# A change to a kernel

A Trainium2 kernel in Tile. Each change is traced through the code before it is run; then its result is given, and at the end why.

## The inputs

From the reference program:

~~~python
D_MODEL = 1024
BATCH = 1
SEQ = 256
DEPTH = 1
CHUNK = 64
Q_BLOCK = 128
MLA_HEADS = 8
Q_LORA = 384
KV_LORA = 256
NOPE_DIM = 64
ROPE_DIM = 32
V_DIM = 64
ROPE_THETA = 10000.0
POOL_WIDTH = 512
POOL_WINDOWS = (2, 4, 8, 16)
N_POOL_GROUPS = len(POOL_WINDOWS)
POOL_GROUP_DIM = POOL_WIDTH // N_POOL_GROUPS
MEM_LEN = 256
MEM_HEADS = 4
MEM_HEAD_DIM = D_MODEL // MEM_HEADS
N_GROUPS = 4
EXPERTS_PER_GROUP = 8
N_EXPERTS = N_GROUPS * EXPERTS_PER_GROUP
EXPERT_FF = 256
TOP_K = 2
EPS = 1e-6
IN_SPLITS = tuple(int(v) for v in np.cumsum([Q_LORA, KV_LORA, ROPE_DIM, POOL_WIDTH, D_MODEL]))
IN_COLS = Q_LORA + KV_LORA + ROPE_DIM + POOL_WIDTH + 2 * D_MODEL
DEPTH_2 = 2
GRID_W = 64
HEAD_DIM = 64
A_Q_HEADS = 8
A_KV_HEADS = 2
A_GROUP = A_Q_HEADS // A_KV_HEADS
B_HEADS = 4
B_V_DIM = 2 * HEAD_DIM
A_WIDTH = A_Q_HEADS * HEAD_DIM
B_WIDTH = B_HEADS * B_V_DIM
A_Q_COLS = A_Q_HEADS * HEAD_DIM
A_KV_COLS = A_KV_HEADS * HEAD_DIM
B_QK_COLS = 2 * B_HEADS * HEAD_DIM
N_BRANCH = 2
def setup_inputs(seed=0):
    out = dict(first_inputs(seed))
    for name, value in second_inputs(seed + 1).items():
        if name != "x":
            out[name + "_2"] = value
    return out
def setup_inputs(seed=0):
    import zlib
    import numpy as np
    out = dict(_drawn_inputs(seed))
    spreads = {}
    factors = {'mix_norm_g': 4.214,
     'q_norm_g': 8.0,
     'kv_norm_g': 7.362,
     'xattn_norm_g': 8.0,
     'mem_norm_g': 7.152,
     'b_router_group': 8.0,
     'b_router_expert': 4.045,
     'final_norm_g': 3.037,
     'ada_b_2': 4.83,
     'norm_g_2': 7.346,
     'qk_g_2': 8.0,
     'lam_p_2': 3.19,
     'subln_g_2': 38.707,
     'b_gate_2': 51.074,
     'final_g_2': 8.304}
    for name, (base, spread) in spreads.items():
        noise = np.random.default_rng([zlib.crc32(name.encode()), seed]).standard_normal(out[name].shape)
        drawn = base * np.exp(spread * noise) if base else spread * noise
        out[name] = __import__('jax').numpy.asarray(drawn.astype(out[name].dtype))
    for name, factor in factors.items():
        out[name] = (out[name] * factor).astype(out[name].dtype)
    return out
~~~

## The kernel

This version passes the check below. Parts that the changes do not touch are left out, as marked.

~~~python
import math
from contextlib import ExitStack
import numpy as np
import concourse.bass as bass
import concourse.tile as tile
from concourse import mybir
from concourse.bass import ds
F32 = mybir.dt.float32
F32R = mybir.dt.float32r
I32 = mybir.dt.int32
AF = mybir.ActivationFunctionType
ALU = mybir.AluOpType
AX = mybir.AxisListType
PSUM = bass.MemoryType.PSUM
P = 128
D = 1024
S = 256
NT = 2
KD = D // P
# ... lines 20 to 22 left out
FB = 256
NFB = FF // FB
DEPTH2 = 2
CAP = 32
MIX_S4 = 8
MIX_PT = 8
NGRP = 8
EPG = 4
OVER = 3
PIECE = 1024
N_RAW = 4
N_MORE = 11
N_HI = 8
# ... lines 36 to 40 left out
def _constants():
# ... lines 42 to 48 left out
    before = np.broadcast_to(np.tri(8, 8, -1, dtype=np.float32), (P, 8, 8))
# ... lines 50 to 62 left out
    for g, w in enumerate((2, 4, 8, 16)):
        cnt = np.minimum(t + 1, w).astype(np.float32)
        ok = (t[:, None] <= t[None, :]) & (t[:, None] > t[None, :] - w)
# ... lines 66 to 73 left out
    rows = S // 64
    row = np.repeat(np.arange(rows), 64) - rows // 2
# ... lines 76 to 100 left out
_ROWS = [
# ... lines 102 to 120 left out
ROW_OFF, NROW = _offsets([(n, w) for n, w, _ in _ROWS])
ROW_W = {n: w for n, w, _ in _ROWS}
class Piece:
    __slots__ = ("key", "kind", "n", "src", "off", "raw", "hi", "lo", "tag", "t_load", "t_hi", "place")
    def __init__(self, key, kind, n, src):
        self.key, self.kind, self.n, self.src = key, kind, n, src
        self.off = self.raw = self.hi = self.lo = self.tag = None
        self.t_load = self.t_hi = -LAG
# ... lines 129 to 131 left out
        raw = self.place[0][0] if self.tag is None else self.raw
        return raw[:, i * 512:(i + 1) * 512]
class Stream:
    def __init__(self, K, order):
        self.K = K
        self.rec = order is None
        self.order = [] if order is None else order
        self.pos = self.i_dma = self.i_hi = self.i_lo = self.clock = 0
        self.live = {"raw": 0, "hi": 0, "lo": 0, "more": 0}
        self.cap = {"raw": N_RAW, "hi": N_HI, "lo": N_HI, "more": N_MORE}
        self.more = None
        self.more_end = -1
        self.hold = self.hold_hi = math.inf
        self.extra = []
        self.deferred = []
        self.ada_done = {}
    def _load(self, p, tag):
        K = self.K
# ... lines 150 to 163 left out
    def _hi(self, p):
        K = self.K
        self.live["hi"] += 1
        p.t_hi = self.clock
        p.hi = K.wpool.tile([P, PIECE], F32R, name="whi", tag="hi", bufs=N_HI)
        for sl in self._halves(p):
            K.nc.scalar.activation(p.hi[:, sl], p.raw[:, sl], AF.Copy)
    def _lo(self, p):
        K = self.K
        self.live["lo"] += 1
        p.lo = K.wpool.tile([P, PIECE], F32R, name="wlo", tag="lo", bufs=N_HI)
        for sl in self._halves(p):
            K.nc.vector.tensor_sub(p.lo[:, sl], p.raw[:, sl], p.hi[:, sl].bitcast(F32))
        self.live[p.tag] -= 1
        p.raw = None
# ... lines 179 to 181 left out
        order, live, cap = self.order, self.live, dict(self.cap, raw=raw)
# ... lines 183 to 271 left out
    def _ada(self, p):
        _, l, m, i = p.key
        self.K.ada_piece(l, m, i, p.raw)
        self.live[p.tag] -= 1
        p.raw = None
# ... lines 277 to 294 left out
def plan(order):
# ... lines 296 to 306 left out
    at = []
# ... lines 308 to 318 left out
    for x, n in enumerate(ADA_N):
        lo, hi = first + phase.index(x) + (12 if x == 0 else 0), first + len(phase) - phase[::-1].index(x)
# ... lines 321 to 328 left out
        at[i] = (cap, at[i][1])
# ... lines 330 to 339 left out
class Kernel:
    def __init__(self, ctx, tc, aps, order):
        self.tc, self.nc, self.a = tc, tc.nc, aps
        self.ctx = ctx
        e = ctx.enter_context
        self.cpool = e(tc.tile_pool(name="cpool", bufs=1))
        self.wpool = e(tc.tile_pool(name="wpool", bufs=1))
        self.dram = e(tc.tile_pool(name="dram", bufs=1, space=bass.MemoryType.DRAM))
        self.psum = e(tc.tile_pool(name="psum", bufs=1, space=PSUM))
        self.S = Stream(self, order)
        self._filler, self._filled = [], 0
        self._later = []
# ... lines 352 to 357 left out
    def ct(self, shape, dt=F32, name="c", tag=None, bufs=1):
        return self.cpool.tile(shape, dt, name=name, tag=tag or name, bufs=bufs)
    def ps(self, tag, name="ps"):
        bufs = {"acc": 4, "mm": 2, "tr": 2}[tag]
        return self.psum.tile([P, 512], F32, name=name, tag=tag, bufs=bufs)
    def load(self, dst, src):
        self.tc.keep_in_program_order(self.nc.scalar.dma_start(dst, src))
    def row(self, dst, name, off=0, n=None, pin=True):
        n = ROW_W[name] if n is None else n
        r = self.a["rows"]
        (self.load if pin else self.nc.scalar.dma_start)(dst, bass.AP(tensor=r.tensor, offset=r.offset + ROW_OFF[name] + off,
                                              ap=[[0, P], [1, n]]))
# ... lines 370 to 377 left out
    def tr(self, out, in_):
        k = in_.shape[0]
        self.nc.tensor.transpose(out, in_, self.ident[:k, :k])
    def rsqrt(self, y, v, t, scale, n=1):
        V = self.nc.vector
# ... lines 383 to 398 left out
    def warm(self, n, after=None, tag="mm"):
# ... lines 400 to 410 left out
        return self.cpool.tile([P, 16], F32, name=name, tag="small", bufs=24)[:, :n]
    def ss(self, dst, src, scale=1.0):
# ... lines 413 to 415 left out
        return self.cpool.tile([P, 16], F32, name="stat", tag="small", bufs=24)
    def rstd(self, st, width, two=True):
        V = self.nc.vector
# ... lines 419 to 424 left out
    def split_T(self, hi, lo, src, gain=None):
        A, V = self.nc.scalar, self.nc.vector
# ... lines 427 to 432 left out
    def transpose_split(self, hi, lo, src, kts, t, k0=0):
        for b in range(0, kts, 4):
            n = min(4, kts - b)
            o = self.ps("tr")
# ... lines 437 to 456 left out
    def dense(self, name, hi, lo, kt, width, src, evac, cb=512, tag="acc", outer=None, mid=None, pre=None, post=None):
# ... lines 458 to 462 left out
        for gi, (blocks, out) in enumerate(groups):
# ... lines 464 to 471 left out
            for si, (t, (b, n, g, gn)) in enumerate(steps):
# ... lines 473 to 480 left out
                for k in range(gn):
                    sk = (slice(None), g + k, slice(t * P, (t + 1) * P))
                    self.mm3(o, hi[sk], lo[sk], p.hi[:, k * n:(k + 1) * n], p.lo[:, k * n:(k + 1) * n],
                             g + k == 0, g + k == kt - 1)
                if last and post is not None and si == len(steps) - 2:
# ... lines 486 to 492 left out
                if gi == 0 and mid is not None and t == 0 and (b, n, g, gn) == parts[-2]:
                    mid()
                self.tick()
                if si < len(steps) - 1:
                    yield False
            yield True
    def run(self, gen):
        for _ in gen:
# ... lines 501 to 512 left out
    def c_load(self, q):
        self.c_row = self.ct([P, D], name="c_row", tag="adaacc", bufs=2)
        c = self.a["c_row"]
        c = bass.AP(tensor=c.tensor, offset=c.offset, ap=[[0, P], [1, D]])
        self.tc.keep_in_program_order(q.dma_start(self.c_row, c))
    def c_silu(self):
        for sl in (slice(0, 512), slice(512, D)):
            self.nc.scalar.activation(self.c_row[:, sl], self.c_row[:, sl], AF.Silu)
    def ada_piece(self, l, m, i, raw):
        if i == 0:
            self.ada_accs[(l, m)] = self.ct([P, KD], name="acolt", tag="acol", bufs=7)
        r = self.ada_accs[(l, m)][:, i:i + 1]
        part = self.small(1, "apart")
        junk = self.ct([P, 512], mybir.dt.bfloat16, name="ajunk")
        for sl, acc, out in ((slice(0, 512), self.gcol("ada_b", (l * 9 + m) * 8 + i), part), (slice(512, D), part, r)):
            self.nc.vector.tensor_tensor_reduce(out=junk, in0=raw[:, sl], in1=self.c_row[:, sl], scale=1.0, scalar=acc,
                                                op0=ALU.mult, op1=ALU.add, accum_out=out)
    def ada_finish(self, l, m):
        nc = self.nc
        r = self.ada_accs.pop((l, m))
        if m % 3 == 1:
            g = self.gcol("norm_g", (l * 3 + m // 3) * 8, 8)
            nc.vector.scalar_tensor_tensor(r, r, 1.0, g, op0=ALU.add, op1=ALU.mult)
        elif m % 3 == 2:
            d = self.dram.tile([D], F32, name="gate", tag="gate", bufs=2)
            col, r = r, self.ct([P, D], name="growt", tag="grow", bufs=3)
            nc.gpsimd.dma_start(d.rearrange("(k p) -> p k", p=P), col)
            nc.gpsimd.dma_start(r, d.unsqueeze(0).to_broadcast([P, D]))
# ... lines 541 to 554 stand in the diff
        r = self.ct([P, D], name="growt", tag="grow", bufs=3)
        self.row(r, name, pin=pin)
        return r
    def build(self):
        nc = self.nc
        a = self.a
        A = nc.scalar
        self.h = [self.ct([P, D], name=f"h{t}") for t in range(NT)]
        self.cst = self.ct([P, 256], name="cst")
        self.ident, self.ones = self.cst[:, 0:128], self.cst[:, 128:256]
        self.cols = self.ct([P, NCOL], name="cols")
        self.xh = self.ct([P, KD, S], F32R, name="xh")
        self.xl = self.ct([P, KD, S], F32R, name="xl")
        self.ada_accs = {}
        self.zero = self.ct([P, P], mybir.dt.bfloat16, name="zero")
# ... lines 570 to 575 left out
        self.S.pump(raw=2)
        nc.sync.dma_start(self.h[1], a["x"][P:2 * P, :])
        A.dma_start(self.ones, a["ones"])
# ... lines 579 to 585 left out
    def phase(self, name):
        return self.tc.tile_pool(name=name, bufs=1, reuse_waits="tile")
    def mixer(self, nrm):
        nc, a = self.nc, self.a
        A, V, T = nc.scalar, nc.vector, nc.tensor
        nxt = None
        with self.phase("mix1") as pool:
            def s4(shape, dt=F32, name="s4"):
                return pool.tile(shape, dt, name=name, tag="s4", bufs=12)
            def pt(shape, name="pt"):
                return pool.tile(shape, F32, name=name, tag="pt", bufs=4)
            kvrow = pt([P, 256], "kvrow")
            qrow = pt([P, 384], "qrow")
            self.row(kvrow, "kv_norm_g")
            self.row(qrow, "q_norm_g")
            pos = self.ct([P, 2], I32, name="pos")
            invf = self.ct([P, 16], name="invf")
            self.load(pos, a["pos"])
            self.load(invf, a["invf"])
            cs = self.ct([P, 2, 2, 16], name="cs")
            rs = nrm.rs
            def tables():
                posf = self.small(2)
                V.tensor_copy(posf, pos)
                ang = self.ct([P, 2, 16], name="ang")
                for t in range(NT):
                    V.tensor_scalar(ang[:, t], invf, posf[:, t: t + 1], None, op0=ALU.mult)
                kk = self.ct([P, 2, 16], name="kk")
# ... lines 614 to 617 left out
                for j, quarter in ((0, 0.25), (1, 0.0)):
                    V.tensor_scalar(kk, ang, float(np.float32(0.5 / math.pi)), quarter, op0=ALU.mult, op1=ALU.add)
                    V.tensor_scalar(kk, kk, 12582912.0, None, op0=ALU.add)
                    V.tensor_scalar(kk, kk, -12582912.0, None, op0=ALU.add)
                    r = cs[:, j]
                    V.scalar_tensor_tensor(r, kk, -float(c1), ang, op0=ALU.mult, op1=ALU.add)
# ... lines 624 to 694 left out
            for gp in range(2):
                o = self.ps("acc")
                for j in range(2):
                    gi = 2 * gp + j
# ... lines 699 to 716 left out
            def pool_y():
                for gp in range(2):
                    o = self.ps("acc")
                    for j in range(2):
                        gi = 2 * gp + j
                        T.matmul(o[:, j * S:(j + 1) * S], lhsT=pw[:, gi, :], rhs=dT[:, gi, :], start=True, stop=True)
                    for j in range(2):
                        gi = 2 * gp + j
# ... lines 725 to 742 left out
                        o = self.ps("tr")
# ... lines 744 to 780 left out
                    o = self.ps("tr")
# ... lines 782 to 791 left out
                ov = self.ps("tr")
# ... lines 793 to 827 left out
    def cross(self, nrm, pool):
        nc, a = self.nc, self.a
        A, V, T = nc.scalar, nc.vector, nc.tensor
        def s8(shape, dt=F32, name="s8"):
            return pool.tile(shape, dt, name=name, tag="s8", bufs=6)
        def pt(shape, name="pt"):
            return pool.tile(shape, F32, name=name, tag="pt", bufs=5)
# ... lines 835 to 840 left out
        rs = nrm.rs
# ... lines 842 to 851 left out
            o = self.ps("tr")
# ... lines 853 to 901 left out
            o = self.ps("tr")
# ... lines 903 to 908 left out
            ov = self.ps("tr")
# ... lines 910 to 920 left out
        nxt.wr = m[:, n:n + KD * 36].rearrange("p (k n) -> p k n", k=KD)
# ... lines 922 to 933 left out
        def xo_get(q, b):
            wo[q, b] = self.S.get(("w_xo", q, b), "S", PIECE,
                                  lambda i: _kp(i["w_xo"][0][q * 256:(q + 1) * 256, b * 512:(b + 1) * 512]))
        def part(t, b, kh, o):
            for q in (2 * kh, 2 * kh + 1):
# ... lines 939 to 941 left out
                for k in range(2):
                    kt = 2 * q + k
                    sk = (slice(None), kt, slice(t * P, (t + 1) * P))
                    sl = slice(k * 512, (k + 1) * 512)
                    self.mm3(o, self.xh[sk], self.xl[sk], p.hi[:, sl], p.lo[:, sl], kt == 0, kt == KD - 1)
                if t == 1:
                    self.S.done(p)
        def oT(hp, t):
            o = self.ps("tr")
# ... lines 951 to 953 left out
            sl = (slice(None), slice(4 * hp, 4 * hp + 4), slice(t * P, (t + 1) * P))
            self.split_T(self.xh[sl], self.xl[sl], o.rearrange("p (k c) -> p k c", k=4))
        p = scores(1, 0)
        oT(0, 0)
        acc = [self.ps("acc", "xo") for _ in range(2)]
# ... lines 959 to 980 left out
    def moe(self, nrm, pool):
        nc, a, S_ = self.nc, self.a, self.S
        A, V, T = nc.scalar, nc.vector, nc.tensor
        E = 32
        def one(shape, dt=F32, name="m", bufs=1):
            return pool.tile(shape, dt, name=name, tag=name, bufs=bufs)
        def x8(shape, dt=F32, name="x8"):
            return pool.tile(shape, dt, name=name, tag="s8", bufs=6)
        def pt(shape, name):
            return pool.tile(shape, F32, name=name, tag="pt", bufs=5)
        cst, wr, br = nrm.cst, nrm.wr, nrm.br
        tri, iota = cst[:, 0:128], cst[:, 128:128 + CAP]
        down = cst[:, 128 + CAP + 256:128 + CAP + 264]
# ... lines 994 to 1013 stand in the diff
        rts = [one([P, 120], name="rt", bufs=2) for _ in range(NT)]
        def route(t):
            lgo = self.ps("mm")
            for b in range(2):
                o = self.ps("tr")
# ... lines 1019 to 1027 stand in the diff
            ex, rank = (w[:, o:o + 32].rearrange("p (g e) -> p g e", g=4) for o in (56, 80 + 8))
            lx = lg[:, 4:36].rearrange("p (g e) -> p g e", g=4)
            cmp = self.ct([P, 512], mybir.dt.bfloat16, name="ajunk")
            ge, gt = (cmp[:, o:o + 256].rearrange("p (g a b) -> p g a b", g=4, a=8) for o in (0, 256))
            V.scalar_tensor_tensor(lg, lgo[:, :36], rs[t], br, op0=ALU.mult, op1=ALU.add)
            mine, other = (lx.unsqueeze(n).to_broadcast([P, 4, 8, 8]) for n in (3, 2))
            V.tensor_tensor(ge, other, mine, op=ALU.is_ge)
            V.tensor_tensor(gt, other, mine, op=ALU.is_gt)
            V.tensor_tensor(ge, ge, before.unsqueeze(1).to_broadcast([P, 4, 8, 8]), op=ALU.mult)
# ... lines 1037 to 1047 left out
            V.tensor_reduce(gm, lx, axis=AX.X, op=ALU.max)
            V.tensor_tensor(ex, lx, gm.unsqueeze(2).to_broadcast([P, 4, 8]), op=ALU.subtract)
            A.activation(ex, ex, AF.Exp)
            V.tensor_tensor(ex, ex, m_t.bitcast(F32), op=ALU.mult)
            V.tensor_reduce(sc[:, 4:5], ex, axis=AX.XY, op=ALU.add)
            V.tensor_tensor(sc[:, 5:6], sc[:, 4:5], sc[:, 2:3], op=ALU.mult)
            V.reciprocal(sc[:, 6:7], sc[:, 5:6])
            V.tensor_scalar(cw[:, t, :E].rearrange("p (g e) -> p g e", g=4), ex, sc[:, 6:7], None, op0=ALU.mult)
            A.activation(cw[:, t, E:], rs[t], AF.Copy)
# ... lines 1057 to 1064 stand in the diff
        total = one([P, 1], name="total")
        def rank(t):
            V.tensor_scalar(off[:, t], msk[:, t].bitcast(F32), -1000.0, 1000.0, op0=ALU.mult, op1=ALU.add)
            o = rko[:, t * E:(t + 1) * E]
            if t:
# ... lines 1070 to 1108 stand in the diff
            es, gs = slice(8 * q, 8 * q + 8), slice(q * 256, (q + 1) * 256)
            def g(t):
                return V.tensor_tensor(G[:, t, es], rk[:, t, es].unsqueeze(2).to_broadcast([P, 8, CAP]),
                                       iota.unsqueeze(1).to_broadcast([P, 8, CAP]), op=ALU.is_equal)
            def mm(o, k2, t):
# ... lines 1114 to 1121 stand in the diff
                if k2 % 2:
                    V.tensor_copy(xv, ov)
                else:
                    A.activation(xv, ov, AF.Copy)
# ... lines 1126 to 1135 stand in the diff
                            ev(o[k2], k2)
                    yield
            else:
                for t in range(NT):
                    g(t)
                for k2 in range(4):
                    o = self.ps("tr")
                    for t in range(NT):
                        mm(o, k2, t)
                    ev(o, k2)
        cws, rss = one([P, NGRP], name="cws"), one([P, NGRP], name="rss")
        cwt = one([P, 2, E], name="cwt")
        def slot_weights(q):
            o = self.ps("tr")
            for j in range(2):
                for t in range(NT):
                    T.matmul(o[:, j * (E + 1):(j + 1) * (E + 1)], lhsT=Gf[:, t, (2 * q + j) * P:(2 * q + j + 1) * P],
                             rhs=cw[:, t], start=(t == 0), stop=(t == 1))
            ov = o[:, :2 * (E + 1)].rearrange("p (j e) -> p j e", j=2)
            js = slice(2 * q, 2 * q + 2)
            V.tensor_copy(rss[:, js].unsqueeze(2), ov[:, :, E:])
            V.tensor_tensor(cwt, ov[:, :, :E], blk[:, js], op=ALU.mult)
# ... lines 1158 to 1161 left out
        GT = x8([P, NGRP, S], F32R, name="GT")
        def g_T(j2):
            o = self.ps("tr")
            for j in range(2):
                for t in range(NT):
                    self.tr(o[:, (2 * j + t) * P:(2 * j + t + 1) * P], Gf[:, t, (2 * j2 + j) * P:(2 * j2 + j + 1) * P])
            A.activation(GT[:, 2 * j2:2 * j2 + 2, :], o.rearrange("p (j s) -> p j s", j=2), AF.Copy)
        acc = [[self.ps("acc", f"macc{t}{b}") for b in range(2)] for t in range(NT)]
        def combine(j, yh, yl, bs=(0, 1), last=False):
            for b in bs:
                for x in range(2 * NT):
                    t, i = (x % 2, x // 2) if last else divmod(x, 2)
                    y = (yh, yl)[i]
                    m = T.matmul(acc[t][b], lhsT=GT[:, j, t * P:(t + 1) * P], rhs=y[:, b * 512:(b + 1) * 512],
                                 start=(j == 0 and i == 0), stop=(j == NGRP - 1 and i == 1))
                    self.last_mm = m.ins
        def src(j, h, kind, k, b=0):
            def f(i):
                out = []
                for e in range(EPG * j + 2 * h, EPG * j + 2 * h + 2):
                    if kind == "gu":
                        out += [i["w_exp_gate"][0, e][k * P:(k + 1) * P], i["w_exp_up"][0, e][k * P:(k + 1) * P]]
                    else:
                        out.append(i["w_exp_down"][0, e][k * P:(k + 1) * P, b * 512:(b + 1) * 512])
                return np.concatenate(out, axis=1)
            return f
        prev = None
        for j in range(NGRP):
            gu = self.ps("mm")
            for k in range(KD):
                for h in range(2):
                    p = S_.get(("gu", j, k, h), "R", PIECE, src(j, h, "gu", k))
                    for e in (2 * h, 2 * h + 1):
                        c = (j % 2) * P + e * CAP
                        T.matmul(gu[e * CAP:(e + 1) * CAP, :], lhsT=xg[j // 2][:, k, c:c + CAP],
                                 rhs=p.half(e % 2), start=(k == 0), stop=(k == KD - 1),
                                 tile_position=(0, e * CAP))
# ... lines 1199 to 1207 stand in the diff
            hid = pt([P, FB], name="hid")
            V.scalar_tensor_tensor(hid, gu[:, FB:], cws[:, j:j + 1], si, op0=ALU.mult, op1=ALU.mult)
            if j:
                combine(j - 1, *prev)
            o = self.ps("tr")
            for k in range(2):
                self.tr(o[:, k * P:(k + 1) * P], hid[:, k * P:(k + 1) * P])
# ... lines 1215 to 1228 stand in the diff
                for k, h in ((0, 0), (0, 1), (1, 0), (1, 1)):
                    p = S_.get(("dn", j, k, b, h), "R", PIECE, src(j, h, "dn", k, b))
                    for e in (2 * h, 2 * h + 1):
                        T.matmul(ys[b][e * CAP:(e + 1) * CAP, :], lhsT=hT[:, k, e * CAP:(e + 1) * CAP],
                                 rhs=p.half(e % 2), start=(k == 0), stop=(k == 1),
                                 tile_position=(0, e * CAP))
                    S_.done(p)
                sl = slice(b * 512, (b + 1) * 512)
                with self.tc.high_priority(300 if j == NGRP - 1 else 0):
                    A.activation(yh[:, sl], ys[b], AF.Copy)
                    V.tensor_sub(yl[:, sl], ys[b], yh[:, sl].bitcast(F32))
                    if j == NGRP - 1:
                        combine(j, yh, yl, (b,), True)
                        self.res_ev(1.0)(0, b, acc[0][b])
                        fin.pre(0, b)
                        with self.tc.issue_after(fin.scaled_by_gain):
                            self.res_ev(1.0)(1, b, acc[1][b])
# ... lines 1246 to 1256 stand in the diff
        with self.tc.issue_after(fin.last[1][0]):
            self.c_silu()
# ... lines 1259 to 1275 stand in the diff
                def load(i, q):
# ... lines 1277 to 1289 stand in the diff
                V.tensor_copy(hT.rearrange("p t c -> p (t c)"), tp)
                for b in range(2):
                    for k in range(2):
                        load(k, KD + 2 * b + k)
                    for t in range(NT):
                        for k in range(2):
                            T.matmul(gu[t], lhsT=hT[:, t, k * P:(k + 1) * P], rhs=w[k], start=(k == 0), stop=(k == 1))
                        self.res_ev(1.0)(t, b, gu[t])
    def res_gate(self, t, b, o, row, f):
        V = self.nc.vector
        tmp = self.ct([P, 512], name="rg", tag="xf", bufs=2)
        sl = slice(b * 512, (b + 1) * 512)
        V.scalar_tensor_tensor(tmp, o, f, row[:, sl], op0=ALU.mult, op1=ALU.mult)
# ... lines 1303 to 1309 left out
    def ffn(self, l, w, nrm, nxt):
        nc, S_ = self.nc, self.S
        A, V, T = nc.scalar, nc.vector, nc.tensor
        with self.phase(f"ffn{l}{w}") as pool:
            i3 = 2 * w
            S_.more_places(pool, ("dn2", l, w, NFB - 1, 1))
            def gu_src(i):
                def f(inp):
                    sl = slice(i * FB, (i + 1) * FB)
# ... lines 1319 to 1322 left out
            def gu_part(o, t, q, p):
                for k in range(2):
                    kt = 2 * q + k
                    sl = (slice(None), kt, slice(t * P, (t + 1) * P))
                    self.mm3(o, self.xh[sl], self.xl[sl], p.hi[:, k * 512:(k + 1) * 512],
                             p.lo[:, k * 512:(k + 1) * 512], kt == 0, kt == KD - 1)
            def act(i, t, o):
                si = pool.tile([P, FB], F32, name="si", tag="si", bufs=2)
                A.activation(si, o[:, :FB], AF.Silu)
                pr = pool.tile([P, FB], F32, name="pr", tag="pr", bufs=4)
                V.tensor_tensor(pr, o[:, FB:], si, op=ALU.mult)
                prod[(i, t)] = pr
            hT = {}
            def tp(i, t):
                o = self.ps("tr")
# ... lines 1338 to 1340 left out
                hi = pool.tile([P, 2, P], F32R, name="hTh", tag="hTh", bufs=4)
                lo = pool.tile([P, 2, P], F32R, name="hTl", tag="hTl", bufs=4)
                self.split_T(hi, lo, o[:, :256].rearrange("p (k c) -> p k c", k=2))
                hT[(i, t)] = (hi, lo)
            def down(i, t, ps):
                hi, lo = hT.pop((i, t))
                for b in range(2):
                    for k in range(2):
                        sl = slice(b * 512, (b + 1) * 512)
                        self.mm3(acc[t][b], hi[:, k], lo[:, k], ps[k].hi[:, sl], ps[k].lo[:, sl],
                                 i == 0 and k == 0, i == NFB - 1 and k == 1)
            def dn_get(i):
                return [S_.get(("dn2", l, w, i, k), "S", PIECE,
                               lambda inp, k=k: inp["ffn_wd_2"][l, w][i * FB + k * P:i * FB + (k + 1) * P])
                        for k in range(2)]
            def gu_get(i, q):
                return S_.get(("ffn", l, w, i, q), "S", PIECE, lambda inp: _kp(gu_src(i)(inp)[q * 256:(q + 1) * 256]))
# ... lines 1358 to 1407 left out
            row = S_.ada_need(l, 3 * i3 + 2)
            def fin(t):
# ... lines 1410 to 1423 left out
    def mix2(self, l, nrm, nxt):
        nc, a, S_ = self.nc, self.a, self.S
        A, V, T = nc.scalar, nc.vector, nc.tensor
        lam_init = 0.8 - 0.6 * float(np.exp(-0.3 * l))
        with self.phase(f"mix2{l}") as pool:
            def s4(shape, dt=F32, name="s4"):
                return pool.tile(shape, dt, name=name, tag="s4", bufs=MIX_S4)
            def pt(shape, name="pt"):
                return pool.tile(shape, F32, name=name, tag="pt", bufs=MIX_PT)
# ... lines 1433 to 1474 left out
                o = self.ps("tr")
# ... lines 1476 to 1563 left out
                o = self.ps("tr")
# ... lines 1565 to 1593 left out
                ov = self.ps("tr")
# ... lines 1595 to 1609 left out
                o = self.ps("tr")
# ... lines 1611 to 1636 left out
                ov = self.ps("tr")
# ... lines 1638 to 1674 left out
            row = S_.ada_need(l, 5)
# ... lines 1676 to 1682 left out
    def g(self, *args):
        K = getattr(self, "K", self)
        with K.tc.high_priority(URGENT):
            return f(self, *args)
    return g
class NormGain:
    def __init__(self, K, name):
        self.K = K
        self.g = K.gain_row(name)
        self.xs, self.st, self.rs = [None] * NT, [None] * NT, [None] * NT
    @urgent
    def pre(self, t, b):
        K = self.K
# ... lines 1696 to 1698 left out
        sl = slice(b * 512, (b + 1) * 512)
# ... lines 1700 to 1705 left out
        K = self.K
        K.transpose_split(K.xh, K.xl, self.xs[t], KD, t)
        self.xs[t] = None
class NormFirst(NormGain):
    def __init__(self, K, name):
        self.K, self.name = K, name
        self.st, self.rs = [None] * NT, [None] * NT
    @urgent
    def pre(self, t, b):
        K = self.K
# ... lines 1716 to 1721 left out
    def post(self, t):
        K = self.K
        for b in range(2):
            o = K.ps("tr")
# ... lines 1726 to 1728 left out
            xf = K.ct([P, 4, P], name="xf", tag="xf", bufs=2)
            K.nc.vector.tensor_tensor(xf, o.rearrange("p (k c) -> p k c", k=4), K.gcol(self.name, 4 * b, 4)
                                      .unsqueeze(2).to_broadcast([P, 4, P]), op=ALU.mult)
            sl = (slice(None), slice(4 * b, 4 * b + 4), slice(t * P, (t + 1) * P))
            K.split_T(K.xh[sl], K.xl[sl], xf)
class NormOut:
    def __init__(self, K, name):
        self.K = K
        self.g = K.gain_row(name)
        self.st = [None] * NT
    @urgent
    def pre(self, t, b):
        K = self.K
# ... lines 1742 to 1744 left out
        if b == 1:
            r = K.rstd(self.st[t], D)
            for c in range(2):
                sl = slice(c * 512, (c + 1) * 512)
# ... lines 1749 to 1754 left out
class NormMod:
    def __init__(self, K, l, i):
        self.K, self.l, self.i = K, l, i
        self.xs, self.st = [None] * NT, [None] * NT
    @urgent
    def pre(self, t, b):
        K = self.K
# ... lines 1762 to 1764 left out
        if b == 1:
            self.xs[t] = K.xs_tile()
            self.scaled(t, K.h[t], K.rstd(self.st[t], D))
    def scaled(self, t, x, r):
        K = self.K
        v = K.nc.vector.tensor_scalar(self.xs[t][:, :512], x[:, :512], r, None, op0=ALU.mult)
        a = K.nc.scalar.activation(self.xs[t][:, 512:], x[:, 512:], AF.Copy, scale=r)
        return v.ins, a.ins
    @urgent
    def post(self, t):
        K = self.K
        A, V = K.nc.scalar, K.nc.vector
# ... lines 1777 to 1779 left out
        for b in range(2):
            o = K.ps("tr")
# ... lines 1782 to 1784 left out
            xf = K.ct([P, 4, P], name="xf", tag="xf", bufs=2)
            for k in range(4):
                kt = 4 * b + k
                ok = o[:, k * P:(k + 1) * P]
                if b == 0:
                    A.activation(xf[:, k], ok, AF.Identity, bias=sh[:, kt:kt + 1], scale=sc[:, kt:kt + 1])
                else:
                    V.tensor_scalar(xf[:, k], ok, sc[:, kt:kt + 1], sh[:, kt:kt + 1], op0=ALU.mult, op1=ALU.add)
            hi = K.xh[:, 4 * b:4 * b + 4, t * P:(t + 1) * P]
            lo = K.xl[:, 4 * b:4 * b + 4, t * P:(t + 1) * P]
# ... lines 1795 to 1804 stand in the diff
        V = K.nc.vector
        if b == 0:
            self.st[t] = K.stat()
            self.xs[t] = K.xs_tile()
        st = self.st[t]
        sl = slice(b * 512, (b + 1) * 512)
        xs, hs = self.xs[t][:, sl], K.h[t][:, sl]
        self.scaled_by_gain = V.tensor_tensor(xs, hs, self.g[:, sl], op=ALU.mult).ins
        if b == 0:
            junk = K.ct([P, 512], mybir.dt.bfloat16, name="ajunk")
            V.tensor_tensor_reduce(out=junk, in0=hs, in1=hs, scale=1.0, scalar=0.0, op0=ALU.mult, op1=ALU.add,
                                   accum_out=st[:, 0:1])
            K.ss(st[:, 5:6], xs)
        else:
            K.ss(st[:, 1:2], hs)
            V.scalar_tensor_tensor(st[:, 7:8], st[:, 0:1], EPS, st[:, 5:6], op0=ALU.mult, op1=ALU.add)
            V.tensor_scalar(st[:, 7:8], st[:, 7:8], EPS * EPS * D, None, op0=ALU.add)
            K.ss(st[:, 6:7], xs)
            V.scalar_tensor_tensor(st[:, 8:9], st[:, 1:2], EPS, st[:, 7:8], op0=ALU.mult, op1=ALU.add)
            V.tensor_scalar(st[:, 8:9], st[:, 8:9], st[:, 6:7], None, op0=ALU.add)
            K.rsqrt(st[:, 10:11], st[:, 8:9], st[:, 9:10], math.sqrt(D))
            self.last[t] = self.scaled(t, self.xs[t], st[:, 10:11])
    def rest(self, t):
        h = self.K.h[t]
        self.K.nc.vector.scalar_tensor_tensor(h, h, self.K.rstd(self.st[t], D), self.g, op0=ALU.mult, op1=ALU.mult)
_FIXED = [
    ("x", (S, D)), ("c_row", (D,)), ("mem", (S, D)), ("cols", (P, NCOL)), ("rows", (NROW,)),
    ("pool_w", (4, P, P)), ("w_router", (D, 36)),
]
def _build(order):
# ... lines 1835 to 1838 left out
    for name, shape in _FIXED + [(k, v.shape) for k, v in consts.items()]:
        aps[name] = nc.dram_tensor(f"in_{name}_dram", shape, F32, kind="ExternalInput").ap()
    aps["pos"] = nc.dram_tensor("in_pos_dram", (P, 2), I32, kind="ExternalInput").ap()
    n = P * PIECE
# ... lines 1843 to 1851 left out
    aps["w"] = nc.dram_tensor("in_w_dram", (n,), F32, kind="ExternalInput").ap()
    aps["wm"] = nc.dram_tensor("in_wm_dram", (192, P, PIECE), F32, kind="ExternalInput").ap()
    aps["out"] = nc.dram_tensor("out_0_dram", (S, D), F32, kind="ExternalOutput").ap()
# ... lines 1855 to 1858 left out
def _arrays(inputs, order, consts):
# ... lines 1860 to 1864 left out
    arr["in_cols_dram"] = np.ascontiguousarray(np.concatenate([f(i) for _, f in _COLS], axis=1))
    arr["in_rows_dram"] = np.ascontiguousarray(np.concatenate([np.asarray(f(i)).reshape(-1) for _, _, f in _ROWS]))
    arr["in_pool_w_dram"] = np.ascontiguousarray(i["pool_w"][0])
    arr["in_w_router_dram"] = np.ascontiguousarray(np.concatenate([i["w_router_group"][0], i["w_router_expert"][0]], axis=1))
    arr["in_pos_dram"] = np.ascontiguousarray(i["positions"].reshape(NT, P).T)
    w, wm = [], []
    for p in order:
        v = p.src(i)
        (wm if p.kind == "R" else w).append(np.ascontiguousarray(v).reshape(-1))
# ... lines 1874 to 1876 left out
def kernel(**inputs):
    from concourse.bass_utils import run_bass_kernel_spmd
    _, order, _ = _build(None)
# ... lines 1880 to 1882 left out
~~~

## The check

Each version is built for the chip and then run in the instruction-level simulator with its race detector on. The run must end, and the outputs must be finite and agree with the reference within bounds. A version can fail by a data race, a semaphore race, a deadlock, NaN or inf, wrong values, a read of memory that it has not written, or a refusal by the build. The simulator fills memory that was never written with NaN and refuses most reads of bytes that still belong to an earlier tile. Tile gives a tile its slot at its first write; tiles of one tag take their slots in the order in which the code first writes them, while other ready work may be reordered; a deadlock over slots is found when the kernel is built.

## Change 1, to the kernel above

~~~diff
--- before.py
+++ after.py
@@ -541,14 +541,17 @@
         self.S.ada_done[(l, m)] = r
     def xs_tile(self, dt=F32, name="xs"):
         return self.cpool.tile([P, D], dt, name=name, tag="xs", bufs=2)
-    def gain_row_pe(self, name, tile):
+    def gain_rows(self, name, tile):
+        rows = self.a["rows"]
+        r = [tile()[0:1] for _ in range(2)]
+        for b in range(2):
+            self.load(r[b], bass.AP(tensor=rows.tensor, offset=rows.offset + ROW_OFF[name] + b * 512, ap=[[0, 1], [1, 512]]))
+        return r
+    def gain_row_pe(self, rows):
         r = self.ct([P, D], name="growt", tag="grow", bufs=3)
-        rows = self.a["rows"]
         for b in range(2):
-            row = tile()[0:1]
-            self.load(row, bass.AP(tensor=rows.tensor, offset=rows.offset + ROW_OFF[name] + b * 512, ap=[[0, 1], [1, 512]]))
             o = self.ps("tr")
-            self.nc.tensor.matmul(o, lhsT=self.ones[0:1], rhs=row, start=True, stop=True)
+            self.nc.tensor.matmul(o, lhsT=self.ones[0:1], rhs=rows[b], start=True, stop=True)
             self.nc.scalar.activation(r[:, b * 512:(b + 1) * 512], o, AF.Copy)
         return r
     def gain_row(self, name, pin=True):
@@ -994,20 +997,20 @@
         before = cst[:, 128 + CAP + 264:].rearrange("p (a b) -> p a b", a=8)
         blk = cst[:, 128 + CAP:128 + CAP + 256].rearrange("p (j e) -> p j e", j=NGRP)
         xf = [self.ct([P, 4, P], name="xf", bufs=2) for _ in range(2)]
-        ws = [x8([P, 2, PIECE], name="w") for _ in range(3)]
-        xnT = x8([P, KD, S], name="xnT")
+        ws = [x8([P, 2, PIECE], name="w") for _ in range(4)]
         ex = [([self.ct([P, D], name="adaacc", bufs=2)], True) for _ in range(2)]
         ex.append(([x.rearrange("p k c -> p (k c)") for x in xf], True))
-        ex += [([self.ct([P, D], name="wgrow", tag="grow", bufs=3)], False) for _ in range(2)]
-        ex += [([w[:, i]], n == 0) for n, w in enumerate(ws) for i in range(2)]
-        ex += [([pt([P, 512], "wpt") for _ in range(2)], False) for _ in range(2)]
+        ex += [([self.ct([P, D], name="wgrow", tag="grow", bufs=3)], n == 1) for n in range(2)]
+        ex += [([w[:, i]], n < 2) for n, w in enumerate(ws) for i in range(2)]
+        ex[-4:-4] = [([pt([P, 512], "wpt") for _ in range(2)], False) for _ in range(2)]
         S_.extra += ex
         S_.pump()
         trr, onr = one([P, P], F32R, name="trr"), one([P, P], F32R, name="onr")
         A.activation(trr, tri, AF.Copy)
         A.activation(onr, self.ones, AF.Copy)
         xn, rs = nrm.xs, nrm.rs
-        G = x8([P, 2, E, CAP], F32R, name="G")
+        G = x8([P, 2, E, CAP], name="G")
+        xnT = G[:, 1].rearrange("p e s -> p (e s)").rearrange("p (b c) -> p b c", b=2)
         cw = one([P, 2, E + 1], name="cw")
         cwo = one([P, 2, E], name="cwo")
         msk = one([P, 2, E], F32R, name="msk")
@@ -1019,9 +1022,9 @@
                 for k in range(4):
                     kt = 4 * b + k
                     self.tr(o[:, k * P:(k + 1) * P], xn[t][:, kt * P:(kt + 1) * P])
-                A.activation(xnT[:, 4 * b:4 * b + 4, t * P:(t + 1) * P], o.rearrange("p (k c) -> p k c", k=4), AF.Copy)
+                A.activation(xnT[:, b], o, AF.Copy)
             for k in range(KD):
-                m = T.matmul(lgo[:, :36], lhsT=xnT[:, k, t * P:(t + 1) * P], rhs=wr[:, k], start=(k == 0),
+                m = T.matmul(lgo[:, :36], lhsT=xnT[:, k // 4, (k % 4) * P:(k % 4 + 1) * P], rhs=wr[:, k], start=(k == 0),
                              stop=(k == KD - 1))
             w = rts[t]
             lg, ohg, key, gm, sc = w[:, 0:36], w[:, 36:40], w[:, 40:44], w[:, 44:48], w[:, 48:56]
@@ -1057,8 +1060,6 @@
             if t == 1:
                 self.warm(WARM[2], m.ins, "tr")
             return chosen.ins
-        hi = [self.xh.rearrange("p k s -> p (k s)")[:, t * D:(t + 1) * D] for t in range(NT)]
-        lo = [self.xl.rearrange("p k s -> p (k s)")[:, t * D:(t + 1) * D] for t in range(NT)]
         off = one([P, 2, E], name="off")
         rk = one([P, 2, E], name="rk2")
         rko = self.ps("mm", "rk")
@@ -1070,39 +1071,34 @@
                 T.matmul(o, lhsT=onr, rhs=msk[:, 0], start=True, stop=False)
             T.matmul(o, lhsT=trr, rhs=msk[:, t], start=t == 0, stop=True)
             V.tensor_tensor(rk[:, t], o, off[:, t], op=ALU.add)
-        def split(t, b):
-            sl = slice(b * 512, (b + 1) * 512)
-            A.activation(hi[t][:, sl], xn[t][:, sl], AF.Copy)
-            V.tensor_sub(lo[t][:, sl], xn[t][:, sl], hi[t][:, sl].bitcast(F32))
         for _ in range(2):
             next(nrm.tail)
         with self.tc.high_priority(100):
             route(0)
             rank(0)
         self.run(nrm.tail)
-        S_.extra.append(([self.ct([P, D], name="wgrow", tag="grow", bufs=3)], False))
+        for x in ("xh", "xl"):
+            w = self.ct([P, 2, PIECE], name="w" + x, tag=x)
+            S_.extra += [([w[:, i]], x == "xh") for i in range(2)]
+        S_.extra.append(([self.ct([P, D], name="wgrow", tag="grow", bufs=3)], True))
         S_.pump()
-        split(0, 0)
-        split(0, 1)
         with self.tc.high_priority(100):
             chosen = route(1)
             with self.tc.issue_after(chosen):
                 rank(1)
-                split(1, 0)
         def count():
             o = self.ps("tr")
             for t in range(NT):
                 T.matmul(o[:, :E], lhsT=onr, rhs=msk[:, t], start=t == 0, stop=t == 1)
             V.tensor_reduce(total, o[:, :E], axis=AX.X, op=ALU.max)
-        Gr = G.rearrange("p t e s -> p t (e s)")
-        Gf = G.bitcast(F32).rearrange("p t e s -> p t (e s)")
+        Gf = G.rearrange("p t e s -> p t (e s)")
         xg = []
         def overflow():
             cnti = one([P, 1], I32, name="cnti")
             V.tensor_copy(cnti, total)
             V.tensor_scalar(cwo, rk, float(CAP) - 0.5, None, op0=ALU.is_ge)
             V.tensor_tensor(cwo, cwo, cw[:, :, :E], op=ALU.mult)
-            self.overflow(xnT, cwo, rs, cnti, pool)
+            self.overflow(xn, cwo, rs, cnti, pool)
         def gather(q):
             x = x8([P, KD, 2 * P], name="xg")
             xg.append(x)
@@ -1114,8 +1110,8 @@
                 for kk in range(2):
                     c = (2 * k2 + kk) * P
                     ok = o[:, kk * 256:(kk + 1) * 256]
-                    T.matmul(ok, lhsT=hi[t][:, c:c + P], rhs=Gr[:, t, gs], start=(t == 0 and kk == 0), stop=False)
-                    T.matmul(ok, lhsT=lo[t][:, c:c + P], rhs=Gr[:, t, gs], start=False, stop=(t == 1 and kk == 1))
+                    T.matmul(ok, lhsT=xn[t][:, c:c + P], rhs=Gf[:, t, gs], start=(t == 0 and kk == 0),
+                             stop=(t == 1 and kk == 1))
             def ev(o, k2):
                 xv = x[:, 2 * k2:2 * k2 + 2, :]
                 ov = o.rearrange("p (k c) -> p k c", k=2)
@@ -1126,10 +1122,7 @@
             if q == 0:
                 o = [self.ps("acc", "xg") for _ in range(4)]
                 for t in range(NT):
-                    gi = g(t)
-                    if t == 1:
-                        with self.tc.issue_after(gi.ins):
-                            split(1, 1)
+                    g(t)
                     for k2 in range(4):
                         mm(o[k2], k2, t)
                         if t == 1:
@@ -1199,9 +1192,9 @@
                     S_.done(p)
                 if k == 1 and j % 2 == 0:
                     slot_weights(j // 2)
-                if k == 2 and j % 2 == 0:
+                if k == 2 and j % 2 == 1:
                     g_T(j // 2)
-                if k == 3 and j % 2 == 0 and j < NGRP - 2:
+                if k == 3 and j % 2 == 1 and j < NGRP - 2:
                     self.run(gather(j // 2 + 1))
             si = pt([P, FB], name="si")
             A.activation(si, gu[:, :FB], AF.Silu, scale=rss[:, j:j + 1])
@@ -1215,14 +1208,10 @@
             hT = pt([P, 2, P], name="hT")
             V.tensor_copy(hT, o[:, :256].rearrange("p (k c) -> p k c", k=2))
             ys = [self.ps("tr", "y"), self.ps("mm", "y")]
-            if j < NGRP - 1:
-                yh, yl = self.xs_tile(F32R, "yh"), self.xs_tile(F32R, "yl")
-            else:
-                y = x8([P, 2, D], F32R, name="y")
-                yh, yl = y[:, 0], y[:, 1]
-            prev = (yh, yl)
+            y = self.ct([P, 2, D], F32R, name="y", tag="xl")
+            prev = yh, yl = y[:, 0], y[:, 1]
             if j == 2:
-                fin = NormFinal(self, "final_norm_g", 0, 0, lambda: pt([P, 512], "grow1"))
+                fin = NormFinal(self, 0, 0, rows)
             if j == NGRP - 1:
                 S_.hold_after(0, 1)
             for b in range(2):
@@ -1246,11 +1235,14 @@
                         fin.pre(1, b)
                         if b == 1:
                             self.warm(WARM[3], self.last_mm)
+            if j == 1:
+                rows = self.gain_rows("final_norm_g", lambda: pt([P, 512], "grow1"))
             if j == OVER:
                 overflow()
         S_.hold = S_.hold_hi = math.inf
         with self.tc.issue_after(fin.last[0][0]), self.tc.issue_after(fin.last[0][1]):
             S_.pump()
+        self.xh, self.xl = (self.ct([P, KD, S], F32R, name=x) for x in ("xh", "xl"))
         with self.tc.high_priority(300):
             fin.post(0)
         self.c_load(nc.sync)
@@ -1259,17 +1251,25 @@
             for t in range(NT):
                 fin.rest(t)
         return fin
-    def overflow(self, xnT, cwo, rs, cnti, pool):
+    def overflow(self, xn, cwo, rs, cnti, pool):
         nc, a = self.nc, self.a
         A, V, T = nc.scalar, nc.vector, nc.tensor
         wm = a["wm"]
         E = mybir.EngineType
         n = nc.values_load(cnti[0:1, 0:1], engines=[E.PE, E.Activation, E.DVE, E.Pool], min_val=0, max_val=S)
         w = [pool.tile([P, 512], F32, name="wo", tag="pt", bufs=5) for _ in range(2)]
-        si, hid, hT = (pool.tile([P, NT, FB], F32, name=x, tag="pt", bufs=5) for x in ("si", "hid", "hT"))
+        hid, hT, xT = (pool.tile([P, NT, FB], F32, name=x, tag="pt", bufs=5) for x in ("hid", "hT", "xT"))
+        xd = self.dram.tile([KD, P, S], F32, name="xT", tag="xT", bufs=1)
         wc = pool.tile([P, NT], F32, name="wc")
         gu, tp = [self.ps("mm") for _ in range(NT)], self.ps("tr")
         with self.tc.If(n > CAP):
+            for t in range(NT):
+                for b in range(2):
+                    for k in range(4):
+                        self.tr(tp[:, k * P:(k + 1) * P], xn[t][:, b * 512 + k * P:b * 512 + (k + 1) * P])
+                    V.tensor_copy(w[1], tp)
+                    nc.gpsimd.dma_start(xd[4 * b:4 * b + 4, :, t * P:(t + 1) * P].rearrange("k p c -> p k c"),
+                                        w[1].rearrange("p (k c) -> p k c", k=4))
             for e in range(NGRP * EPG):
                 j, h = divmod(e, EPG)
                 sl = slice((h % 2) * 512, (h % 2 + 1) * 512)
@@ -1277,13 +1277,14 @@
                     nc.gpsimd.dma_start(w[i], wm[j * 24 + 2 * q + h // 2][:, sl])
                 for k in range(KD):
                     load(k % 2, k)
+                    nc.gpsimd.dma_start(xT[:, k % 2], xd[k])
                     for t in range(NT):
-                        T.matmul(gu[t], lhsT=xnT[:, k, t * P:(t + 1) * P], rhs=w[k % 2], start=(k == 0),
+                        T.matmul(gu[t], lhsT=xT[:, k % 2, t * P:(t + 1) * P], rhs=w[k % 2], start=(k == 0),
                                  stop=(k == KD - 1))
                 for t in range(NT):
-                    A.activation(si[:, t], gu[t][:, :FB], AF.Silu, scale=rs[t])
+                    A.activation(hid[:, t], gu[t][:, :FB], AF.Silu, scale=rs[t])
                     V.tensor_tensor(wc[:, t:t + 1], cwo[:, t, e:e + 1], rs[t], op=ALU.mult)
-                    V.scalar_tensor_tensor(hid[:, t], gu[t][:, FB:], wc[:, t:t + 1], si[:, t], op0=ALU.mult,
+                    V.scalar_tensor_tensor(hid[:, t], gu[t][:, FB:], wc[:, t:t + 1], hid[:, t], op0=ALU.mult,
                                            op1=ALU.mult)
                     for k in range(2):
                         self.tr(tp[:, (2 * t + k) * P:(2 * t + k + 1) * P], hid[:, t, k * P:(k + 1) * P])
@@ -1795,10 +1796,10 @@
             A.activation(hi, xf, AF.Copy)
             V.tensor_sub(lo, xf, hi.bitcast(F32))
 class NormFinal(NormMod):
-    def __init__(self, K, name, l, i, tile):
+    def __init__(self, K, l, i, rows):
         super().__init__(K, l, i)
         self.last = [None] * NT
-        self.g = K.gain_row_pe(name, tile)
+        self.g = K.gain_row_pe(rows)
     @urgent
     def pre(self, t, b):
         K = self.K
~~~

### Trace

1. Hunks in order.
 - `gain_rows` loads two [1,512] rows; `gain_row_pe(rows)` keeps only the matmuls and copies.
 - `ws` goes from 3 to 4 tiles of tag `s8`; the `xnT` tile goes; grow and w place flags change; the pt places move before the last four w places.
 - `G` becomes F32, and `xnT` is a view of `G[:, 1]`.
 - `route` copies to `xnT[:, b]`.
 - `hi`/`lo` and `split` go. Tags `xh` and `xl` carry `wxh`/`wxl` as stream places.
 - `gather` uses `xn` and F32 `Gf`.
 - `g_T` and later gathers move to odd j.
 - `y` is tag `xl`, bufs 1, for every j. `fin` takes `rows`, loaded at j == 1. `self.xh, self.xl` are made anew at the end.
 - `overflow` transposes `xn` through a DRAM tile `xd`; `xT` is added and `si` removed.
 - `NormFinal` signature.

2. View shapes. `G` is [P,2,32,32]; `G[:, 1]` has 32*32 = 1024 elements, seen as [P,2,512]. `A.activation(xnT[:, b], o, ...)` is 512 to 512. The read `xnT[:, k // 4, (k % 4) * P:...]` for k=0, 5, 7 gives block 0 col 0, block 1 col 128, block 1 col 384, matching kt = 4b+k. Every byte is written before the router reads it.

3. Does the alias lose data? route(0) writes, its matmuls read, route(1) overwrites, then `g(1)` of gather(0) writes `G[:, 1, 0:8]`. All are accesses of one tile, so Tile orders them as WAR. The former late reader, overflow, now gets `xn`. `G[:, 0]` is never used as xnT. Closed.

4. Gather arithmetic. lhsT `xn[t][:, c:c+P]` and rhs `Gf` are both F32, no mixing with F32R. Flags in one bank: t=0,kk=0 starts and clears the bits of the 2 KiB bank; kk=1 without start finds clear bits and overwrites; t=1 adds on both halves. This is the disjoint-column idiom the Trainium skill gives on its PSUM page. A one-hot F32 product keeps the value at least as well as hi plus lo.

5. Does `xn` live long enough? Tag `xs`, bufs 2. Readers: route, gather(0), gathers at j=1,3,5, overflow at j=3. `yh`/`yl` no longer take `xs`. The next `xs_tile` is in `fin.pre(0, 0)` at j=7, after the last gather. Two live, two slots.

6. Moved work. gather(q) for q=1,2,3 now at j=1,3,5 (`j < NGRP - 2` is 6); `xg[j // 2]` is needed at j=2,4,6. slot_weights(1) at j=2 reads G columns 256..511, written at j=1. g_T(0) at j=1,k=2 writes GT[:, 0:2]; the first reader is `combine(0)` after j=1's k loop. combine(2) at j=3 follows g_T(1) at j=3; combine(6) at j=7 follows g_T(3), whose G part came at j=5. Each write precedes its reader in the code.

7. Slots of `s8` (6). First writes: w0..w3, G, xg0 = 6. GT at j=1,k=2 and xg1 at j=1,k=3 need two slots, while xg0 is still read. Can w2 and w3 be free? Their flags are False; the pump lines are left out, but the old list (w0 True, w1 and w2 False) needed exactly w1 and w2 for GT and xg1 at j=0, with xnT, G, xg0, w0 held. So False reads as used once. With up to 4 raw places ahead, the 15 extras end near piece index 18, and j=0 consumes 24. Both are free by j=1. Later: w0, w1, G, GT and two xg = 6. It fits with none spare; `y` no longer asks for one.

8. Slots of `pt` (5). wpt takes 4; at j=0 si, hid and hT need more. The wpt places now stand 10th and 11th rather than 12th and 13th, so they take gu pieces (at most index 14 with 4 raw ahead), all consumed before hid. At j=2: two rows, si, hid, hT = 5. The rows are read by `gain_row_pe` at j=2 and are gone by j=3. Overflow: two w, hid, hT, xT = 5, as before.

9. Tag `xl`, one slot. y_0's first write waits for both halves of wxl. Their pieces fall later in the code than y_0's first write. Does this cycle? The b=1 matmuls write ys[1] (`mm`) from hT and the pieces; none needs y_0. Even pieces of j=1 would feed gu in the other `mm` slot, also independent of y_0. Other ready work goes ahead of the waiting write. y_j itself comes after `combine(j - 1, *prev)`, the last reader of y_(j-1). No cycle, and no reader of y_(j-1) after y_j's write.

10. Tag `xh`. wxh's first write follows `self.run(nrm.tail)`, where the cross matmuls reading the old xh end. At the end a `S_.pump()` precedes the new `self.xh`. Could a long-lived piece sit in wxh? The pump lines are left out; the True place made of `xf` has the same need, as `fin.post(0)` also writes tag `xf`. The printed lines show nothing worse for xh. New `self.xl` waits for y_7, read by the last combine before it. Both are written by posts before the ffn reads them; sizes stay 8 KiB.

11. Tag `grow` (3). wgrow0 is False, the other two True. `growt` at j=2 needs one slot and gets wgrow0's. Nothing else printed in the loop asks for `grow`.

12. Rows. `tile()[0:1]` is [1,512]; lhsT `ones[0:1]` is K=1, partition 0 on both. `rows` is bound at the end of j=1, before j=2. The pinned load needs a pt slot, free by then.

13. Overflow branch. For each t, b four transposes fill `tp`, DVE copies it to `w[1]`, and a gpsimd DMA stores it as k,p,c into `xd`. The four stores cover 8x128x256 entirely. `xd[k]` goes into `xT[:, k % 2]` ([P,256]). Do DRAM read-after-write DMAs stay ordered? The Trainium skill's DMA page demands a completion wait; `xd` is a Tile pool tile, like `gate` in `ada_finish`, so Tile emits it. `w[1]` reuse is tracked likewise. DMA never touches PSUM. In-place `hid` is an elementwise read and write at the same address; one PSUM input per DVE instruction. Values equal the former ones.

14. Dtypes and space. GT and y remain F32R written by ACT/DVE; combine pairs F32R with F32R. `Gf` transposes use the F32 ident. No tag grows; `xd` is in DRAM.

15. Weighing. No certain fault was found. The riskiest new access is y_0's write in the single `xl` slot behind wxl, closed by the matmuls that read the wxl pieces not needing y_0. The residue is the unseen pump code with the tight `s8`, `xh` and `grow` slots, where a failure would be a deadlock at build. The forecast is a pass.

Verdict before the run: it passes the check (chance of passing: 80 in 100).

### Result

The version passed the check. It also gave the right result on a Trainium2 chip.

## Why change 1 passed

A near version deadlocked:

~~~text
DeadlockException: Deadlock detected!
Tile wxh_2922 (needed by I-2927, InstDMACopy from kernel.py::155) is waiting for a slot of tag 'xh' of pool 'cpool' (bufs=1); all of that tag's slots are held by wxh_2921.
Tile w_3245 (needed by I-3246, InstDMACopy from kernel.py::160) is waiting for a slot of tag 'raw' of pool 'wpool' (bufs=4); all of that tag's slots are held by w_3034, w_3038, w_3042, w_3046.
Tile w_3304 (needed by I-3305, InstDMACopy from kernel.py::160) is waiting for a slot of tag 'hi' of pool 'wpool' (bufs=8); all of that tag's slots are held by w_3110, w_3120, w_3128, w_3139, w_3147, w_3155, w_3169, w_3204.
[cut]
~~~

From that version to this one:

~~~diff
--- before.py
+++ after.py
@@ -1078,6 +1078,7 @@
             rank(0)
         self.run(nrm.tail)
-        S_.extra += [([self.ct([P, KD, S], name="w" + x, tag=x).rearrange("p k s -> p (k s)")[:, i * D:(i + 1) * D]], x == "xh")
-                     for x in ("xh", "xl") for i in range(2)]
+        for x in ("xh", "xl"):
+            w = self.ct([P, 2, PIECE], name="w" + x, tag=x)
+            S_.extra += [([w[:, i]], x == "xh") for i in range(2)]
         S_.extra.append(([self.ct([P, D], name="wgrow", tag="grow", bufs=3)], True))
         S_.pump()
~~~

The place that could most easily break is the single slot behind each of the tags `xh` and `xl`. The stream wants four places there, two per tag, while `self.ct` has a default of `bufs=1`. The line that keeps it right is `w = self.ct([P, 2, PIECE], name="w" + x, tag=x)`, made once per tag. `S_.extra += [([w[:, i]], x == "xh") for i in range(2)]` then makes both places halves of that one tile, 2 x 1024 floats, so both can be loaded while only one slot is held.

The near version called `self.ct` inside the loop over `i`. Each half was therefore a separate tile, four in all, two for one slot. Its message names this: `wxh_2922`, needed by a DMA, waits for tag `xh` with `bufs=1`, held by `wxh_2921`. The waits on `raw` and `hi` are likely the stream backing up behind that load. The exact closing edge is in left-out pump lines. Likely `wxh_2921`, flagged True, was still owed later accesses that stood behind the blocked load.

The deciding rule is slot ownership per tile, from the code and the message. The later `y` in tag `xl` follows `combine(j - 1, *prev)`, the last reader of the previous one.

The trace in hindsight. The forecast was right. Steps 9 and 10 carried it: `y_0` waits for both halves of the one `wxl` tile, and old `xh` readers end before `wxh`. Neither step asked why two places of one tag may be live at once with one slot, which is the point the near version broke. Recounted: 15 places before the `xh`/`xl` ones, 24 pieces per j, six `s8` and five `pt` tiles. Steps 7, 8, 9, 10 and 11 leaned on left-out pump lines and on the guess that False means used once. The pass settles the doubts about deadlock over `s8`, `pt`, `xh`, `xl` and `grow` for this build. Whether either run took the branch `n > CAP` of overflow is not shown.

To carry over. When idle buffers of a tag with one slot are lent out as several places, check that all places are views of one tile, made by one allocation call outside the loop over places; a second tile of that tag must wait for every access of the first.
